# A change to a kernel

A Trainium2 kernel in raw Bass. Each change is traced through the code before it is run; then its result is given, and at the end why.

## The inputs

From the reference program:

~~~python
D_MODEL = 1024
BATCH = 1
SEQ = 1024
DEPTH = 1
DEC_BATCH = 8
DEC_SEQ = 16
PAST_LEN = 256
CHUNK = 64
MIX_WIDTH = D_MODEL
POOL_WIDTH = MIX_WIDTH // 2
POOL_GROUPS = 4
POOL_GROUP_DIM = POOL_WIDTH // POOL_GROUPS
POOL_WINDOWS = (2, 4, 8, 16)
POOL_HIST = max(POOL_WINDOWS) - 1
GMLP_WIDTH = MIX_WIDTH - POOL_WIDTH
GMLP_HEADS = 4
GMLP_HEAD_DIM = GMLP_WIDTH // GMLP_HEADS
GMLP_CHUNK = 128
PEER_HEADS = 8
PEER_NKEYS = 128
PEER_EXPERTS = PEER_NKEYS * PEER_NKEYS
PEER_TOPK = 16
PEER_DKEY = 256
PEER_DHALF = PEER_DKEY // 2
PEER_BLOCK = 256
N_MOD = 6
EPS = 1e-6
kernel_name = "hybrid_pool_gmlp_peer_stream_step"
_drawn_inputs = setup_inputs
def setup_inputs(seed: int = 0) -> dict:
    key = jax.random.key(seed)
    ks = jax.random.split(key, 24)
    f32 = jnp.float32
    nrm = lambda k, shape, s: (jax.random.normal(k, shape, f32) * s).astype(f32)
    D = D_MODEL
    return {
        "x_prompt": nrm(ks[0], (BATCH, SEQ, D), 1.0),
        "x_sample": nrm(ks[1], (DEC_BATCH, DEC_SEQ, D), 1.0),
        "cache_pool": nrm(ks[2], (DEPTH, DEC_BATCH, POOL_HIST, POOL_WIDTH), 1.0),
        "c_prompt": nrm(ks[3], (BATCH, D), 1.0),
        "c_sample": nrm(ks[4], (DEC_BATCH, D), 1.0),
        "w_ada": nrm(ks[5], (DEPTH, D, N_MOD * D), 0.5 * D ** -0.5),
        "b_ada": nrm(ks[6], (DEPTH, N_MOD * D), 0.01),
        "g_norm1": 1.0 + nrm(ks[7], (DEPTH, D), 0.02),
        "w_in": nrm(ks[8], (DEPTH, D, POOL_WIDTH + 2 * GMLP_WIDTH), D ** -0.5),
        "pool_w": nrm(ks[9], (DEPTH, POOL_GROUPS, POOL_GROUP_DIM, POOL_GROUP_DIM), POOL_GROUP_DIM ** -0.5),
        "pool_scale": 1.0 + nrm(ks[10], (DEPTH, POOL_WIDTH), 0.02),
        "gmlp_norm_g": 1.0 + nrm(ks[11], (DEPTH, GMLP_WIDTH), 0.02),
        "gmlp_ws": nrm(ks[12], (DEPTH, GMLP_HEADS, GMLP_CHUNK, GMLP_CHUNK), GMLP_CHUNK ** -0.5),
        "gmlp_bs": nrm(ks[13], (DEPTH, GMLP_HEADS, GMLP_CHUNK), 0.02),
        "w_out": nrm(ks[14], (DEPTH, MIX_WIDTH, D), MIX_WIDTH ** -0.5),
        "g_norm2": 1.0 + nrm(ks[15], (DEPTH, D), 0.02),
        "peer_wq": nrm(ks[16], (DEPTH, D, PEER_HEADS * PEER_DKEY), D ** -0.5),
        "peer_keys": nrm(ks[17], (DEPTH, PEER_HEADS, 2, PEER_NKEYS, PEER_DHALF), PEER_DHALF ** -0.5),
        "peer_u": nrm(ks[18], (DEPTH, PEER_EXPERTS, D), D ** -0.5),
        "peer_v": nrm(ks[19], (DEPTH, PEER_EXPERTS, D), PEER_HEADS ** -0.5),
        "g_final": 1.0 + nrm(ks[20], (D,), 0.02),
    }
def setup_inputs(seed=0):
    import zlib
    import numpy as np
    out = dict(_drawn_inputs(seed))
    spreads = {}
    factors = {'b_ada': 4.083,
     'g_norm1': 2.884,
     'pool_scale': 8.0,
     'gmlp_norm_g': 7.663,
     'gmlp_bs': 22.408,
     'g_norm2': 24.644,
     'g_final': 8.916}
    for name, (base, spread) in spreads.items():
        noise = np.random.default_rng([zlib.crc32(name.encode()), seed]).standard_normal(out[name].shape)
        drawn = base * np.exp(spread * noise) if base else spread * noise
        out[name] = __import__('jax').numpy.asarray(drawn.astype(out[name].dtype))
    for name, factor in factors.items():
        out[name] = (out[name] * factor).astype(out[name].dtype)
    return out
~~~

## The kernel

This version passes the check below. Parts that the changes do not touch are left out, as marked.

~~~python
import concourse.bass as bass
from concourse import mybir
from contextlib import ExitStack
F32 = mybir.dt.float32
F32R = mybir.dt.float32r
BF16 = mybir.dt.bfloat16
U32 = mybir.dt.uint32
ALU = mybir.AluOpType
ACT = mybir.ActivationFunctionType
AX = mybir.AxisListType
P = 128
D = 1024
KD = D // P
HALF = 512
PROMPT_TILES = 8
TILES = 9
STREAMS, STEP = 8, 16
HIST = 15
ZW = 1536
GROUPS = 4
# ... lines 21 to 27 left out
EPS = 1e-6
MODS = 6
SHIFT1, SCALE1, GATE1, SHIFT2, SCALE2, GATE2 = range(MODS)
class Order:
    def __init__(self, eng, sem):
        self.eng, self.sem, self.base, self.n = eng, sem, 0, 0
    def loop(self, base):
        self.base, self.n = base, 0
    def mark(self, ins):
        ins.then_inc(self.sem, 1)
        self.n += 1
    def settle(self):
        self.eng.wait_ge(self.sem, self.base + self.n)
    def then(self, ins):
        self.mark(ins)
        self.settle()
def sems(nc, ctx, stage, names):
    made = {n: ctx.enter_context(nc.semaphore(f"{stage}_{n}")) for n in names.split()}
    return type("Sems", (), made)
def wait(eng, sem, value):
    if not isinstance(value, int) or value > 0:
        eng.wait_ge(sem, value)
def sbuf(nc, ctx, name, shape, dtype=F32):
# ... lines 51 to 58 stand in the diff
        c_rows = sbuf(nc, mem, "c_rows", [NC, D])
        c_silu = sbuf(nc, mem, "c_silu", [NC, D])
        cT = sbuf(nc, mem, "cT", [P, KD, 16])
        ident = sbuf(nc, mem, "ident_a", [P, P])
        selector = sbuf(nc, mem, "selector", [NC, 2, P])
        bias = sbuf(nc, mem, "bias", [NC, MODS * D])
        norm_g = sbuf(nc, mem, "norm_g", [P, 2, D])
        w = [sbuf(nc, mem, f"w_ada{s}", [P, KD, HALF]) for s in range(3)]
        rows = [sbuf(nc, mem, f"mod_row{s}", [NC, HALF]) for s in range(2)]
        spread = sbuf(nc, mem, "mod_spread", [P, 2, MODS, D])
        cT_ps = psum(nc, mem, "cT_ps", [P, KD, 16])
        rows_ps = [psum(nc, mem, f"rows_ps{s}", [NC, HALF]) for s in range(2)]
        spread_ps = [psum(nc, mem, f"spread_ps{s}", [P, 2, HALF]) for s in range(2)]
        w_loaded = [S.w0, S.w1, S.w2]
        w_view = w_ada.rearrange("(k p) n -> p k n", p=P)
        CONSTS = 16 * 5
        block = mem.enter_context(nc.Block())
        @block.sync
        def _(sp):
            sp.dma_start(c_rows[0:1, :], c_prompt).then_inc(S.consts, 16)
            sp.dma_start(c_rows[1:NC, :], c_sample).then_inc(S.consts, 16)
            sp.dma_start(ident[:, :], ident_in).then_inc(S.consts, 16)
            sp.dma_start(selector[:, :, :], selector_in).then_inc(S.consts, 16)
            sp.dma_start(bias[:, :], b_ada.partition_broadcast(NC)).then_inc(S.consts, 16)
            for c in range(CHUNKS):
                if c >= 3:
                    sp.wait_ge(S.rows_ps, c - 2)
                sp.dma_start(w[c % 3][:, :, :], w_view[:, :, c * HALF:(c + 1) * HALF]).then_inc(w_loaded[c % 3], 16)
# ... lines 87 to 92 stand in the diff
            nc.scalar.activation(c_silu[:, :], c_rows[:, :], ACT.Silu).then_inc(S.silu, 1)
            for m in range(MODS):
                act.wait_ge(S.spread, 2 * m + 2)
                act.dma_start(mod_rows[:, m, :, :].rearrange("k p n -> p k n"), spread[:, :, m, :])\
                    .then_inc(S.stored, 16)
            act.wait_ge(S.stored, 16 * MODS)
        @block.vector
        def _(dve):
            dve.wait_ge(S.cT_ps, 1)
            nc.vector.tensor_copy(cT[:, :, 0:NC], cT_ps[:, :, 0:NC]).then_inc(S.cT, 1)
            def finish(c):
                m, half = c // 2, slice(c % 2 * HALF, (c % 2 + 1) * HALF)
                dve.wait_ge(S.spread_ps, c + 1)
                if m in (SCALE1, SCALE2):
                    for kind in range(2):
                        last = nc.vector.scalar_tensor_tensor(
                            out=spread[:, kind, m, half], in0=spread_ps[c % 2][:, kind, :], scalar=1.0,
                            in1=norm_g[:, m // 3, half], op0=ALU.add, op1=ALU.mult)
                else:
                    last = nc.vector.tensor_copy(spread[:, :, m, half], spread_ps[c % 2][:, :, :])
                last.then_inc(S.spread, 1)
# ... lines 114 to 125 left out
        def _(pe):
# ... lines 127 to 132 left out
            def spread_rows(c):
# ... lines 134 to 136 left out
                for kind in range(2):
                    last = nc.tensor.matmul(spread_ps[c % 2][:, kind, :], selector[:, kind, :], rows[c % 2][:, :],
                                            start=True, stop=True)
                last.then_inc(S.spread_ps, 1)
            for c in range(CHUNKS):
                pe.wait_ge(w_loaded[c % 3], (c // 3 + 1) * 16)
                if c >= 2:
                    pe.wait_ge(S.rows, c - 1)
                for k in range(KD):
                    last = nc.tensor.matmul(rows_ps[c % 2][:, :], cT[:, k, 0:NC], w[c % 3][:, k, :],
                                            start=k == 0, stop=k == KD - 1)
                last.then_inc(S.rows_ps, 1)
# ... lines 149 to 164 stand in the diff
        hist = sbuf(nc, mem, "hist", [STREAMS * HIST, HALF])
        pool_w_sb = sbuf(nc, mem, "pool_w_sb", [P, GROUPS, P])
        pool_scale_sb = sbuf(nc, mem, "pool_scale_sb", [P, GROUPS])
        gmlp_g_sb = sbuf(nc, mem, "gmlp_g_sb", [P, HALF])
        ws = sbuf(nc, mem, "ws", [P, 2, GROUPS, P])
        wmT = sbuf(nc, mem, "wmT", [P, 2, GROUPS, P])
# ... lines 171 to 416 stand in the diff
                               "gated_vector gated_pool place_ps placed out0 out1 dve pool")
    HP = HEADS * 2
    WIDE, NARROW = 4, 12
    NW = WIDE * TOPK
    SUMS = NW + NARROW * 4
    with ExitStack() as mem:
        wq_sb = [sbuf(nc, mem, f"wq_sb{b}", [P, KD, HALF]) for b in range(4)]
        keysT = sbuf(nc, mem, "keysT", [P, HP, NKEYS])
        ident = sbuf(nc, mem, "ident_c", [P, P])
        h2T = sbuf(nc, mem, "h2T", [P, KD, P])
        q = sbuf(nc, mem, "q", [P, 4, P])
        qT = sbuf(nc, mem, "qT", [P, HP, P])
# ... lines 429 to 457 left out
        stored = [S.out0, S.out1]
# ... lines 459 to 476 left out
        def periods(eng, choose, place):
            choose(0, True)
            for t in (1,):
                choose(t, True)
                place(t - 1)
            with eng.Fori(2, TILES - 1) as t:
                choose(t, True)
                place(t - 1)
            choose(TILES - 1, False)
            place(TILES - 2)
            place(TILES - 1)
# ... lines 488 to 770 left out
    S = sems(nc, ctx, "exp", "passed consts zero h0 h1 h_split h_used u0 u1 gates vld uT_ps uT_hi uT_lo act_ps gelu "
                             "m m_hi m_lo v_hi v_lo y_ps y_free")
# ... lines 773 to 779 left out
        ident = sbuf(nc, mem, "ident_d", [P, P])
# ... lines 781 to 792 left out
        uT_ps = psum(nc, mem, "uT_ps", [P, KD, P])
# ... lines 794 to 1006 left out
def finishing(nc, ctx, g_final, mod_rows, x1_rows, ff, y_prompt, y_sample):
    S = sems(nc, ctx, "fin", "consts power x0 x1 x_free sumsq mean rstd y0 y1 dve sum")
    with ExitStack() as mem:
        gate2 = sbuf(nc, mem, "gate2", [P, 2, D])
        g = sbuf(nc, mem, "g_final_sb", [P, D])
        power = sbuf(nc, mem, "power_e", [P, 1])
        x1 = [sbuf(nc, mem, f"x1_{s}", [P, D]) for s in range(2)]
        y = [sbuf(nc, mem, f"y{s}", [P, D]) for s in range(2)]
        squares = sbuf(nc, mem, "squares_e", [P, D])
        sumsq = sbuf(nc, mem, "sumsq_e", [P, 1])
        mean = sbuf(nc, mem, "mean_e", [P, 1])
        rstd = sbuf(nc, mem, "rstd_e", [P, 1])
        loaded, stored = [S.x0, S.x1], [S.y0, S.y1]
        block = mem.enter_context(nc.Block())
        def tiles(eng, tile):
            tile(0, 0, 0)
            tile(1, 0, 1)
            with eng.Fori(1, PROMPT_TILES // 2) as i:
                for s in range(2):
                    tile(i * 2 + s, i, s)
            tile(PROMPT_TILES, PROMPT_TILES // 2, 0, sample=True)
# ... lines 1028 to 1031 left out
            def tile(t, i, s, sample=False):
                sp.wait_ge(S.x_free, t + 1)
                sp.dma_start(x1[s][:, :], x1_rows[bass.ds(t, 1), :, :].rearrange("a p d -> p (a d)"))\
                    .then_inc(loaded[s], 16)
# ... lines 1036 to 1041 left out
            def tile(t, i, s, sample=False):
                pool.wait_ge(S.mean, t + 1)
                pool.tensor_tensor(rstd[:, :], mean[:, :], power[:, :], ALU.pow).then_inc(S.rstd, 1)
# ... lines 1045 to 1047 left out
            def tile(t, i, s, sample=False):
                act.wait_ge(S.sum, t + 1)
                nc.scalar.activation(squares[:, :], y[s][:, :], ACT.Square, accum_out=sumsq[:, :]).then_inc(S.sumsq, 1)
                act.wait_ge(S.dve, t * 2 + 2)
                if sample:
                    dst = y_sample.rearrange("b t d -> (b t) d")
                else:
                    dst = y_prompt[0, bass.ds(t * P, P), :]
                act.dma_start(dst, y[s][:, :]).then_inc(stored[s], 16)
# ... lines 1057 to 1060 left out
        def _(dve):
            dve.wait_ge(S.consts, 32)
            def tile(t, i, s, sample=False):
# ... lines 1064 to 1069 left out
                dve.wait_ge(S.sumsq, t + 1)
                nc.vector.tensor_scalar(mean[:, :], sumsq[:, :], 1.0 / D, EPS, ALU.mult, ALU.add).then_inc(S.mean, 1)
                dve.wait_ge(S.sum, t + 1)
                dve.sem_inc(S.x_free, 1)
                dve.wait_ge(S.rstd, t + 1)
                nc.vector.scalar_tensor_tensor(out=y[s][:, :], in0=y[s][:, :], scalar=rstd[:, :], in1=g[:, :],
                                               op0=ALU.mult, op1=ALU.mult).then_inc(S.dve, 1)
            tiles(dve, tile)
def program(nc, a, outs):
    y_prompt, y_sample, pool_prompt_out, pool_sample_out, v_sample_out = outs
    with ExitStack() as ctx:
        mod_rows = nc.dram_tensor("mod_rows", (2, MODS, P, D), F32, kind="Internal").ap()
# ... lines 1082 to 1093 stand in the diff
            finishing(nc, ctx, a["g_final"], mod_rows, x1_rows, ff, y_prompt, y_sample)
_INS = ['x_prompt', 'x_sample', 'cache_pool', 'c_prompt', 'c_sample', 'w_ada', 'b_ada', 'g_norm1', 'w_in', 'pool_w',
        'pool_scale', 'gmlp_norm_g', 'gmlp_ws', 'gmlp_bs', 'w_out', 'g_norm2', 'peer_wq', 'peer_keys', 'peer_u',
        'peer_v', 'g_final']
_OUTS = [(1, 1024, 1024), (8, 16, 1024), (1, 1, 15, 512), (1, 8, 15, 512), (1, 8, 16, 512)]
def _constants():
    import numpy as np
    selector = np.zeros((1 + STREAMS, 2, P), np.float32)
    selector[0, 0, :] = 1
    for t in range(P):
        selector[1 + t // STEP, 1, t] = 1
    bands = np.zeros((P, 5, GROUPS, P), np.float32)
# ... lines 1106 to 1121 left out
def kernel(**inputs):
# ... lines 1123 to 1132 left out
    outs = [nc.dram_tensor(f"out_{i}", shape, F32, kind="ExternalOutput").ap() for i, shape in enumerate(_OUTS)]
# ... lines 1134 to 1136 left out
~~~

## The check

Each version is built for the chip and then run in the instruction-level simulator with its race detector on. The run must end, and the outputs must be finite and agree with the reference within bounds. A version can fail by a data race, a semaphore race, a deadlock, NaN or inf, wrong values, a read of memory that it has not written, or a refusal by the build. The simulator fills memory that was never written with NaN and refuses most reads of bytes that still belong to an earlier tile.

## Change 1, to the kernel above

~~~diff
--- before.py
+++ after.py
@@ -51,8 +51,8 @@
     return ctx.enter_context(nc.sbuf_tensor(name, shape, dtype))
 def psum(nc, ctx, name, shape, dtype=F32):
     return ctx.enter_context(nc.psum_tensor(name, shape, dtype))
-def modulation(nc, ctx, c_prompt, c_sample, w_ada, b_ada, g1, g2, selector_in, ident_in, mod_rows):
-    S = sems(nc, ctx, "mod", "consts silu cT_ps cT w0 w1 w2 rows_ps rows spread_ps spread norm_g stored")
+def modulation(nc, ctx, c_prompt, c_sample, w_ada, b_ada, g1, g2, selector_in, ident_in, w_in, w_in_sb, mod_rows):
+    S = sems(nc, ctx, "mod", "consts silu cT_ps cT w0 w1 w2 rows_ps rows spread_ps spread norm_g stored w_in")
     NC = 1 + STREAMS
     CHUNKS = MODS * D // HALF
     with ExitStack() as mem:
@@ -87,6 +87,10 @@
                 if c == 0:
                     sp.dma_start(norm_g[:, 0, :], g1.partition_broadcast(P)).then_inc(S.norm_g, 16)
                     sp.dma_start(norm_g[:, 1, :], g2.partition_broadcast(P)).then_inc(S.norm_g, 16)
+                if c >= CHUNKS - KD:
+                    k = c - (CHUNKS - KD)
+                    sp.dma_start(w_in_sb[:, k, :], w_in[k * P:(k + 1) * P, :]).then_inc(S.w_in, 16)
+            sp.wait_ge(S.w_in, 16 * KD)
         @block.scalar
         def _(act):
             act.wait_ge(S.consts, CONSTS)
@@ -149,16 +153,27 @@
                 if c:
                     spread_rows(c - 1)
             spread_rows(CHUNKS - 1)
-def mixing(nc, ctx, x_prompt, x_sample, cache_pool, w_in, pool_w, pool_scale, gmlp_g, gmlp_ws, gmlp_bs,
+class Tile:
+    def __init__(self, j, offset=0):
+        self.j, self.offset = j, offset
+        self.n = j * 2 + offset
+        self.half = j + offset // 2
+        self.s = offset % 2
+        known = isinstance(j, int)
+        self.first = known and self.n == 0
+        self.last = self.sample = known and self.n == TILES - 1
+    def after(self, k):
+        return Tile(self.j, self.offset + k)
+def mixing(nc, ctx, x_prompt, x_sample, cache_pool, w_in_sb, pool_w, pool_scale, gmlp_g, gmlp_ws, gmlp_bs,
            w_out, ident_in, bands_in, mod_rows, x1_rows, h2T_tiles, pool_prompt_out, pool_sample_out, v_sample_out):
-    S = sems(nc, ctx, "mix", "passed consts x0 x1 ws_ps ws_sb wm mods sumsq mean rstd h hT_ps hT z_ps zp zu zv "
-                             "vmean vrstd vn gmlp_ps diff diffT pool mixT mix h2T_ps h2T x1_out h2T_out "
-                             "x1_ready outs zero dve")
-    x_loaded = [S.x0, S.x1]
+    S = sems(nc, ctx, "mix", "passed consts early mods_in w_out_in x0 x1 r0 r1 ws_ps ws_sb wm bs_rep zero "
+                             "sumsq mean rstd h_scaled h hT_ps hT z_ps zp zu zv v_squared v_summed vmean vrstd "
+                             "v_scaled vn diff diffT pool pool_mixed gmlp_ps s_biased gmlp_mixed mix mix_read "
+                             "x1_ready sumsq2 mean2 rstd2 h2_scaled h2 h2T_ps h2T x1_out h2T_out outs")
+    x_loaded, r_loaded = [S.x0, S.x1], [S.r0, S.r1]
     with ExitStack() as mem:
-        w_in_sb = sbuf(nc, mem, "w_in_sb", [P, KD, ZW])
         w_out_sb = sbuf(nc, mem, "w_out_sb", [P, KD, D])
-        mods = sbuf(nc, mem, "mods", [P, 5, D])
+        mods = sbuf(nc, mem, "mods", [P, 2, 5, D])
         ident = sbuf(nc, mem, "ident_b", [P, P])
         bands = sbuf(nc, mem, "bands", [P, 5, GROUPS, P])
         BAND_FIRST, BAND_NEXT, BAND_SAMPLE, BAND_BEFORE, BAND_HIST = range(5)
@@ -171,246 +186,397 @@
         bs = sbuf(nc, mem, "bs", [P, 2, GROUPS, P])
         power = sbuf(nc, mem, "power", [P, GROUPS])
         x = [sbuf(nc, mem, f"x_in{s}", [P, D]) for s in range(2)]
-        squares = sbuf(nc, mem, "squares", [P, D])
+        squares = sbuf(nc, mem, "squares", [P, D], BF16)
+        squares2 = sbuf(nc, mem, "squares2", [P, D], BF16)
         sumsq = sbuf(nc, mem, "sumsq", [P, 1])
         mean = sbuf(nc, mem, "mean", [P, 1])
         rstd = sbuf(nc, mem, "rstd", [P, 1])
+        sumsq2 = sbuf(nc, mem, "sumsq2", [P, 1])
+        mean2 = sbuf(nc, mem, "mean2", [P, 1])
+        rstd2 = sbuf(nc, mem, "rstd2", [P, 1])
         h = sbuf(nc, mem, "h", [P, D])
         hT = sbuf(nc, mem, "hT", [P, KD, P])
         p = [sbuf(nc, mem, f"p{s}", [P, HALF]) for s in range(2)]
-        u = sbuf(nc, mem, "u", [P, HALF])
+        uT = sbuf(nc, mem, "uT", [P, GROUPS, P])
         v = sbuf(nc, mem, "v", [P, GROUPS, P])
         vsq = sbuf(nc, mem, "vsq", [P, GROUPS, P])
         vsum = sbuf(nc, mem, "vsum", [P, GROUPS])
         vrstd = sbuf(nc, mem, "vrstd", [P, GROUPS])
+        sT = sbuf(nc, mem, "sT", [P, GROUPS, P])
         diffT = sbuf(nc, mem, "diffT", [P, GROUPS, P])
         mixT = sbuf(nc, mem, "mixT", [P, KD, P])
-        x1 = sbuf(nc, mem, "x1", [P, D])
+        x1 = [sbuf(nc, mem, f"x1_in{s}", [P, D]) for s in range(2)]
+        gated = sbuf(nc, mem, "gated_mix", [P, D])
+        h2 = sbuf(nc, mem, "h2", [P, D])
+        h2T = sbuf(nc, mem, "h2T_b", [P, KD, P])
         t_ps = psum(nc, mem, "t_ps", [P, KD, P])
         z_ps = psum(nc, mem, "z_ps", [P, 3, HALF])
         mix_ps = psum(nc, mem, "mix_ps", [P, 2, HALF])
-        uT_ps, sT_ps = t_ps[:, 0:4, :], t_ps[:, 4:8, :]
-        diff_ps = mix_ps[:, 0, :].rearrange("p (g t) -> p g t", g=GROUPS)
+        diff_ps = psum(nc, mem, "diff_ps", [P, GROUPS, P])
+        sT_ps = mix_ps[:, 0, :].rearrange("p (g t) -> p g t", g=GROUPS)
         pool_ps = mix_ps[:, 1, :].rearrange("p (g t) -> p g t", g=GROUPS)
-        CONSTS = 16 * 19
+        EARLY = 16 * (2 + STREAMS)
+        CONSTS = 16 * 6
         block = mem.enter_context(nc.Block())
-        def tiles(eng, tile):
-            tile(0, 0, 0)
-            tile(1, 0, 1)
-            with eng.Fori(1, PROMPT_TILES // 2) as i:
-                for s in range(2):
-                    tile(i * 2 + s, i, s)
-            tile(PROMPT_TILES, PROMPT_TILES // 2, 0, sample=True)
+        def periods(eng, period):
+            period(Tile(0, 0))
+            period(Tile(0, 1))
+            with eng.Fori(1, 3) as j:
+                period(Tile(j, 0))
+                period(Tile(j, 1))
+            for t in range(6, TILES):
+                period(Tile(3, t - 6))
         @block.sync
         def _(sp):
-            c = S.consts
-            sp.dma_start(w_in_sb[:, :, :], w_in.rearrange("(k p) n -> p k n", p=P)).then_inc(c, 16)
-            sp.dma_start(w_out_sb[:, :, :], w_out.rearrange("(k p) n -> p k n", p=P)).then_inc(c, 16)
-            sp.dma_start(ident[:, :], ident_in).then_inc(c, 16)
-            sp.dma_start(bands[:, :, :, :], bands_in).then_inc(c, 16)
-            sp.dma_start(hist[:, :], cache_pool.rearrange("l b r c -> (l b r) c")).then_inc(c, 16)
-            sp.dma_start(pool_w_sb[:, :, :], pool_w.rearrange("g c d -> c g d")).then_inc(c, 16)
-            sp.dma_start(pool_scale_sb[:, :], pool_scale.rearrange("(g c) -> c g", g=GROUPS),
-                         allow_slow_non_contiguous=True).then_inc(c, 16)
-            sp.dma_start(gmlp_g_sb[:, :], gmlp_g.partition_broadcast(P)).then_inc(c, 16)
-            sp.dma_start(ws[:, 0, :, :], gmlp_ws.rearrange("h i j -> i h j")).then_inc(c, 16)
+            def src(t):
+                if t.sample:
+                    return x_sample.rearrange("b t d -> (b t) d")
+                return x_prompt[0, bass.ds(t.n * P, P), :]
+            def load_x(t):
+                wait(sp, S.h, t.n - 1)
+                sp.dma_start(x[t.s][:, :], src(t)).then_inc(x_loaded[t.s], 16)
+            def load_residual(t):
+                wait(sp, S.h2, t.n - 1)
+                wait(sp, S.x1_out, (t.n - 1) * 16)
+                sp.dma_start(x1[t.s][:, :], src(t)).then_inc(r_loaded[t.s], 16)
+            sp.dma_start(x[0][:, :], src(Tile(0))).then_inc(x_loaded[0], 16)
+            sp.dma_start(mods[:, 0, 0:2, :], mod_rows[0, 0:2, :, :].rearrange("m p n -> p m n"))\
+                .then_inc(S.mods_in, 16)
+            sp.dma_start(ident[:, :], ident_in).then_inc(S.early, 16)
+            sp.dma_start(ws[:, 0, :, :], gmlp_ws.rearrange("h i j -> i h j")).then_inc(S.early, 16)
             sp.wait_ge(S.zero, 1)
             for b in range(STREAMS):
                 span = slice(b * STEP, (b + 1) * STEP)
                 sp.dma_start(ws[span, 1, :, span], gmlp_ws[:, 0:STEP, 0:STEP].rearrange("h i j -> i h j"))\
-                    .then_inc(c, 16)
+                    .then_inc(S.early, 16)
+            sp.dma_start(x[1][:, :], src(Tile(0, 1))).then_inc(x_loaded[1], 16)
+            c = S.consts
             sp.dma_start(bs[:, 0, :, :].rearrange("p h i -> p (h i)"),
                          gmlp_bs.rearrange("h i -> (h i)").partition_broadcast(P)).then_inc(c, 16)
-            sp.dma_start(mods[:, :, :], mod_rows[0, 0:5, :, :].rearrange("m p n -> p m n")).then_inc(c, 16)
-            def tile(t, i, s, sample=False):
-                if not sample:
-                    src = x_prompt[0, bass.ds(t * P, P), :]
-                else:
-                    src = x_sample.rearrange("b t d -> (b t) d")
-                if not (isinstance(t, int) and t < 2):
-                    sp.wait_ge(S.x1_ready, t - 1)
-                sp.dma_start(x[s][:, :], src).then_inc(x_loaded[s], 16)
-            tiles(sp, tile)
-            sp.wait_ge(S.h2T_ps, TILES - 1)
-            sp.dma_start(mods[:, :, :], mod_rows[1, 0:5, :, :].rearrange("m p n -> p m n")).then_inc(S.mods, 16)
+            sp.dma_start(gmlp_g_sb[:, :], gmlp_g.partition_broadcast(P)).then_inc(c, 16)
+            sp.dma_start(pool_w_sb[:, :, :], pool_w.rearrange("g c d -> c g d")).then_inc(c, 16)
+            sp.dma_start(pool_scale_sb[:, :], pool_scale.rearrange("(g c) -> c g", g=GROUPS),
+                         allow_slow_non_contiguous=True).then_inc(c, 16)
+            sp.dma_start(bands[:, :, :, :], bands_in).then_inc(c, 16)
+            sp.dma_start(hist[:, :], cache_pool.rearrange("l b r c -> (l b r) c")).then_inc(c, 16)
+            sp.dma_start(w_out_sb[:, :, :], w_out.rearrange("(k p) n -> p k n", p=P)).then_inc(S.w_out_in, 16)
+            sp.dma_start(mods[:, 0, 2:5, :], mod_rows[0, 2:5, :, :].rearrange("m p n -> p m n"))\
+                .then_inc(S.w_out_in, 16)
+            sp.dma_start(x1[0][:, :], src(Tile(0))).then_inc(r_loaded[0], 16)
+            sp.dma_start(x1[1][:, :], src(Tile(0, 1))).then_inc(r_loaded[1], 16)
+            sp.dma_start(mods[:, 1, :, :], mod_rows[1, 0:5, :, :].rearrange("m p n -> p m n"))\
+                .then_inc(S.mods_in, 16)
+            def period(t):
+                if not (t.last or t.after(1).last):
+                    load_x(t.after(2))
+                if not (t.first or t.last):
+                    load_residual(t.after(1))
+            periods(sp, period)
         @block.gpsimd
         def _(pool):
             pool.memset(ws[:, 1, :, :], 0.0).then_inc(S.zero, 1)
             pool.memset(power[:, :], -0.5).then_inc(S.zero, 1)
+            pool.wait_ge(S.zero, 2)
+            def root(t):
+                pool.wait_ge(S.mean, t.n + 1)
+                pool.tensor_tensor(rstd[:, :], mean[:, :], power[:, 0:1], ALU.pow).then_inc(S.rstd, 1)
+            def head_roots(t):
+                pool.wait_ge(S.vmean, t.n + 1)
+                pool.tensor_tensor(vrstd[:, :], vsum[:, :], power[:, :], ALU.pow).then_inc(S.vrstd, 1)
+            def store_x1(t):
+                pool.wait_ge(S.x1_ready, t.n + 1)
+                pool.sem_inc(S.passed, 1)
+                pool.dma_start(x1_rows[bass.ds(t.n, 1), :, :].rearrange("a p d -> p (a d)"), x1[t.s][:, :])\
+                    .then_inc(S.x1_out, 16)
+            def finish(t):
+                pool.wait_ge(S.mean2, t.n + 1)
+                pool.tensor_tensor(rstd2[:, :], mean2[:, :], power[:, 0:1], ALU.pow).then_inc(S.rstd2, 1)
+                store_x1(t)
+            def store_h2T(t):
+                pool.wait_ge(S.h2T, t.n * 2 + 2)
+                pool.sem_inc(S.passed, 1)
+                pool.dma_start(h2T_tiles[bass.ds(t.n, 1), :, :].rearrange("a p d -> p (a d)"),
+                               h2T[:, :, :].rearrange("p k t -> p (k t)")).then_inc(S.h2T_out, 16)
+            def period(t):
+                if not t.first:
+                    finish(t.after(-1))
+                if not (t.last or t.after(1).last):
+                    root(t.after(2))
+                if not t.first:
+                    store_h2T(t.after(-1))
+                if not t.last:
+                    head_roots(t.after(1))
+            root(Tile(0))
             pool.wait_ge(S.ws_sb, 2)
             pool.affine_select(out=wmT[:, :, :, :], in_=wmT[:, :, :, :], compare_op=ALU.is_ge, fill=0.0, base=0,
                                pattern=[[0, 2 * GROUPS], [1, P]], channel_multiplier=-1).then_inc(S.wm, 1)
-            pool.wait_ge(S.zero, 2)
-            def tile(t, i, s, sample=False):
-                pool.wait_ge(S.mean, t * 2 + 1)
-                pool.tensor_tensor(rstd[:, :], mean[:, :], power[:, 0:1], ALU.pow).then_inc(S.rstd, 1)
-                pool.wait_ge(S.vmean, t + 1)
-                pool.tensor_tensor(vrstd[:, :], vsum[:, :], power[:, :], ALU.pow).then_inc(S.vrstd, 1)
-                pool.wait_ge(S.zp, t + 1)
-                if sample:
-                    for b in range(STREAMS):
-                        pool.dma_start(pool_sample_out[0, b, :, :], p[0][b * STEP + 1:(b + 1) * STEP, :])\
-                            .then_inc(S.outs, 16)
-                    pool.wait_ge(S.vn, t + 1)
-                    pool.dma_start(v_sample_out.rearrange("l b t c -> (l b t) c"),
-                                   v[:, :, :].rearrange("p g c -> p (g c)")).then_inc(S.outs, 16)
-                pool.wait_ge(S.mean, t * 2 + 2)
-                pool.tensor_tensor(rstd[:, :], mean[:, :], power[:, 0:1], ALU.pow).then_inc(S.rstd, 1)
-                pool.wait_ge(S.x1_ready, t + 1)
-                pool.sem_inc(S.passed, 1)
-                pool.dma_start(x1_rows[bass.ds(t, 1), :, :].rearrange("a p d -> p (a d)"), x1[:, :])\
-                    .then_inc(S.x1_out, 16)
-                pool.wait_ge(S.h2T, t * 2 + 2)
-                pool.sem_inc(S.passed, 1)
-                pool.dma_start(h2T_tiles[bass.ds(t, 1), :, :].rearrange("a p d -> p (a d)"),
-                               hT[:, :, :].rearrange("p k t -> p (k t)")).then_inc(S.h2T_out, 16)
-            tiles(pool, tile)
+            root(Tile(0, 1))
+            head_roots(Tile(0))
+            periods(pool, period)
+            finish(Tile(0, TILES - 1))
+            pool.wait_ge(S.zp, TILES)
+            for b in range(STREAMS):
+                pool.dma_start(pool_sample_out[0, b, :, :], p[0][b * STEP + 1:(b + 1) * STEP, :]).then_inc(S.outs, 16)
+            pool.wait_ge(S.vn, TILES)
+            pool.dma_start(v_sample_out.rearrange("l b t c -> (l b t) c"),
+                           v[:, :, :].rearrange("p g c -> p (g c)")).then_inc(S.outs, 16)
+            pool.dma_start(pool_prompt_out[0, 0, :, :], p[1][P - HIST:P, :]).then_inc(S.outs, 16)
+            store_h2T(Tile(0, TILES - 1))
             pool.wait_ge(S.x1_out, 16 * TILES)
             pool.wait_ge(S.h2T_out, 16 * TILES)
-            pool.dma_start(pool_prompt_out[0, 0, :, :], p[1][P - HIST:P, :]).then_inc(S.outs, 16)
             pool.wait_ge(S.outs, 16 * (STREAMS + 2))
         @block.scalar
         def _(act):
-            def tile(t, i, s, sample=False):
-                act.wait_ge(x_loaded[s], (i + 1) * 16)
-                wait(act, S.mean, t * 2)
-                nc.scalar.activation(squares[:, :], x[s][:, :], ACT.Square, accum_out=sumsq[:, :]).then_inc(S.sumsq, 1)
-                act.wait_ge(S.hT_ps, t + 1)
-                wait(act, S.h2T_out, t * 16)
+            def square_x(t):
+                act.wait_ge(x_loaded[t.s], (t.half + 1) * 16)
+                wait(act, S.mean, t.n)
+                nc.scalar.activation(squares[:, :], x[t.s][:, :], ACT.Square, accum_out=sumsq[:, :])\
+                    .then_inc(S.sumsq, 1)
+            def square_x1(t):
+                act.wait_ge(S.x1_ready, t.n + 1)
+                wait(act, S.mean2, t.n)
+                nc.scalar.activation(squares2[:, :], x1[t.s][:, :], ACT.Square, accum_out=sumsq2[:, :])\
+                    .then_inc(S.sumsq2, 1)
+            def copy_hT(t):
+                act.wait_ge(S.hT_ps, t.n + 1)
+                wait(act, S.z_ps, t.n * 3)
                 for half in (slice(0, 4), slice(4, 8)):
                     nc.scalar.activation(hT[:, half, :], t_ps[:, half, :], ACT.Copy).then_inc(S.hT, 1)
-                act.wait_ge(S.z_ps, t * 3 + 1)
-                nc.scalar.activation(p[s][:, :], z_ps[:, 0, :], ACT.Copy).then_inc(S.zp, 1)
-                act.wait_ge(S.z_ps, t * 3 + 2)
-                nc.scalar.activation(u[:, :], z_ps[:, 1, :], ACT.Gelu).then_inc(S.zu, 1)
-                act.wait_ge(S.z_ps, t * 3 + 3)
+            def copy_h2T(t):
+                act.wait_ge(S.h2T_ps, t.n + 1)
+                wait(act, S.h2T_out, t.n * 16)
+                for half in (slice(0, 4), slice(4, 8)):
+                    nc.scalar.activation(h2T[:, half, :], t_ps[:, half, :], ACT.Copy).then_inc(S.h2T, 1)
+            def take_p(t):
+                act.wait_ge(S.z_ps, t.n * 3 + 1)
+                nc.scalar.activation(p[t.s][:, :], z_ps[:, 0, :], ACT.Copy).then_inc(S.zp, 1)
+            def take_u(t):
+                act.wait_ge(S.z_ps, t.n * 3 + 2)
+                wait(act, S.gmlp_mixed, t.n)
+                nc.scalar.activation(uT[:, :, :].rearrange("p g t -> p (g t)"), z_ps[:, 1, :], ACT.Gelu)\
+                    .then_inc(S.zu, 1)
+            def take_v(t):
+                act.wait_ge(S.z_ps, t.n * 3 + 3)
                 nc.scalar.activation(v[:, :, :].rearrange("p g c -> p (g c)"), z_ps[:, 2, :], ACT.Gelu)\
                     .then_inc(S.zv, 1)
-                act.wait_ge(S.diff, t + 1)
-                nc.scalar.activation(diffT[:, :, :], diff_ps, ACT.Copy).then_inc(S.diffT, 1)
-                act.wait_ge(S.x1_ready, t + 1)
-                nc.scalar.activation(squares[:, :], x1[:, :], ACT.Square, accum_out=sumsq[:, :]).then_inc(S.sumsq, 1)
-                act.wait_ge(S.h2T_ps, t + 1)
-                for half in (slice(0, 4), slice(4, 8)):
-                    nc.scalar.activation(hT[:, half, :], t_ps[:, half, :], ACT.Copy).then_inc(S.h2T, 1)
-            tiles(act, tile)
+            def period(t):
+                if not t.last:
+                    copy_hT(t.after(1))
+                if not t.first:
+                    square_x1(t.after(-1))
+                act.wait_ge(S.diff, t.n + 1)
+                nc.scalar.activation(diffT[:, :, :], diff_ps[:, :, :], ACT.Copy).then_inc(S.diffT, 1)
+                if not (t.last or t.after(1).last):
+                    square_x(t.after(2))
+                if not t.last:
+                    take_p(t.after(1))
+                    take_u(t.after(1))
+                if not t.first:
+                    copy_h2T(t.after(-1))
+                if not t.last:
+                    take_v(t.after(1))
+            square_x(Tile(0))
+            copy_hT(Tile(0))
+            square_x(Tile(0, 1))
+            take_p(Tile(0))
+            take_u(Tile(0))
+            take_v(Tile(0))
+            periods(act, period)
+            square_x1(Tile(0, TILES - 1))
+            copy_h2T(Tile(0, TILES - 1))
         @block.vector
         def _(dve):
-            own = Order(dve, S.dve)
-            FIRST, PER_TILE = 2, 7
-            dve.wait_ge(S.consts, CONSTS)
-            dve.wait_ge(S.ws_ps, 1)
-            nc.vector.tensor_copy(wmT[:, 0, :, :], t_ps[:, 0:4, :]).then_inc(S.ws_sb, 1)
-            nc.vector.tensor_copy(wmT[:, 1, :, :], t_ps[:, 4:8, :]).then_inc(S.ws_sb, 1)
-            own.mark(nc.vector.tensor_copy(
-                bs[:, 1, :, :].rearrange("p h (b i) -> p h b i", b=STREAMS),
-                bs[:, 0, :, 0:STEP].rearrange("p h (b i) -> p h b i", b=1)
-                .to_broadcast([P, GROUPS, STREAMS, STEP])))
-            own.then(nc.vector.memset(vsq[:, :, :], 0.0))
-            def tile(t, i, s, sample=False):
-                kind = int(sample)
-                own.loop(FIRST + t * PER_TILE)
-                def normed(src, shift, scale, n):
-                    dve.wait_ge(S.sumsq, t * 2 + n)
-                    nc.vector.tensor_scalar(mean[:, :], sumsq[:, :], 1.0 / D, EPS, ALU.mult, ALU.add)\
-                        .then_inc(S.mean, 1)
-                    dve.wait_ge(S.rstd, t * 2 + n)
-                    own.then(nc.vector.scalar_tensor_tensor(out=h[:, :], in0=src, scalar=rstd[:, :],
-                                                            in1=mods[:, scale, :], op0=ALU.mult, op1=ALU.mult))
-                    nc.vector.tensor_tensor(h[:, :], h[:, :], mods[:, shift, :], ALU.add).then_inc(S.h, 1)
-                if sample:
-                    dve.wait_ge(S.mods, 16)
-                wait(dve, S.h2T_ps, t)
-                normed(x[s][:, :], SHIFT1, SCALE1, 1)
-                dve.wait_ge(S.zv, t + 1)
-                own.then(nc.vector.tensor_tensor(vsq[:, :, :], v[:, :, :], v[:, :, :], ALU.mult))
-                own.then(nc.vector.tensor_reduce(vsum[:, :], vsq[:, :, :], AX.X, ALU.add))
-                nc.vector.tensor_scalar(vsum[:, :], vsum[:, :], 1.0 / P, EPS, ALU.mult, ALU.add)\
-                    .then_inc(S.vmean, 1)
-                dve.wait_ge(S.vrstd, t + 1)
-                own.then(nc.vector.tensor_tensor(v[:, :, :], v[:, :, :],
-                                                 vrstd[:, :].rearrange("p (g c) -> p g c", c=1)
-                                                 .to_broadcast([P, GROUPS, P]), ALU.mult))
+            def norm_x(t):
+                kind = int(t.sample)
+                dve.wait_ge(S.sumsq, t.n + 1)
+                nc.vector.tensor_scalar(mean[:, :], sumsq[:, :], 1.0 / D, EPS, ALU.mult, ALU.add).then_inc(S.mean, 1)
+                dve.wait_ge(S.rstd, t.n + 1)
+                wait(dve, S.hT_ps, t.n)
+                nc.vector.scalar_tensor_tensor(out=h[:, :], in0=x[t.s][:, :], scalar=rstd[:, :],
+                                               in1=mods[:, kind, SCALE1, :], op0=ALU.mult, op1=ALU.mult)\
+                    .then_inc(S.h_scaled, 1)
+                dve.wait_ge(S.h_scaled, t.n + 1)
+                nc.vector.tensor_tensor(h[:, :], h[:, :], mods[:, kind, SHIFT1, :], ALU.add).then_inc(S.h, 1)
+            def mean_x1(t):
+                dve.wait_ge(S.sumsq2, t.n + 1)
+                nc.vector.tensor_scalar(mean2[:, :], sumsq2[:, :], 1.0 / D, EPS, ALU.mult, ALU.add)\
+                    .then_inc(S.mean2, 1)
+            def norm_x1(t):
+                kind = int(t.sample)
+                dve.wait_ge(S.rstd2, t.n + 1)
+                wait(dve, S.h2T_ps, t.n)
+                nc.vector.scalar_tensor_tensor(out=h2[:, :], in0=x1[t.s][:, :], scalar=rstd2[:, :],
+                                               in1=mods[:, kind, SCALE2, :], op0=ALU.mult, op1=ALU.mult)\
+                    .then_inc(S.h2_scaled, 1)
+                dve.wait_ge(S.h2_scaled, t.n + 1)
+                nc.vector.tensor_tensor(h2[:, :], h2[:, :], mods[:, kind, SHIFT2, :], ALU.add).then_inc(S.h2, 1)
+            def norm_v(t):
+                dve.wait_ge(S.zv, t.n + 1)
+                nc.vector.tensor_tensor(vsq[:, :, :], v[:, :, :], v[:, :, :], ALU.mult).then_inc(S.v_squared, 1)
+                dve.wait_ge(S.v_squared, t.n + 1)
+                nc.vector.tensor_reduce(vsum[:, :], vsq[:, :, :], AX.X, ALU.add).then_inc(S.v_summed, 1)
+                dve.wait_ge(S.v_summed, t.n + 1)
+                nc.vector.tensor_scalar(vsum[:, :], vsum[:, :], 1.0 / P, EPS, ALU.mult, ALU.add).then_inc(S.vmean, 1)
+                dve.wait_ge(S.vrstd, t.n + 1)
+                nc.vector.tensor_tensor(v[:, :, :], v[:, :, :], vrstd[:, :].rearrange("p (g c) -> p g c", c=1)
+                                        .to_broadcast([P, GROUPS, P]), ALU.mult).then_inc(S.v_scaled, 1)
+                dve.wait_ge(S.v_scaled, t.n + 1)
                 nc.vector.tensor_tensor(v[:, :, :], v[:, :, :],
                                         gmlp_g_sb[:, :].rearrange("p (g c) -> p g c", g=GROUPS), ALU.mult)\
                     .then_inc(S.vn, 1)
-                dve.wait_ge(S.gmlp_ps, t + 1)
-                own.then(nc.vector.tensor_tensor(vsq[:, :, :], sT_ps, bs[:, kind, :, :], ALU.add))
-                nc.vector.tensor_tensor(mixT[:, 4:8, :], uT_ps, vsq[:, :, :], ALU.mult).then_inc(S.mixT, 1)
-                dve.wait_ge(S.pool, t + 1)
-                nc.vector.tensor_tensor(mixT[:, 0:4, :], pool_ps,
-                                        pool_scale_sb[:, :].rearrange("p (g c) -> p g c", c=1)
-                                        .to_broadcast([P, GROUPS, P]), ALU.mult).then_inc(S.mixT, 1)
-                dve.wait_ge(S.mix, t + 1)
-                wait(dve, S.x1_out, t * 16)
-                own.then(nc.vector.tensor_tensor(x1[:, :], mix_ps[:, :, :].rearrange("p a n -> p (a n)"),
-                                                 mods[:, GATE1, :], ALU.mult))
-                nc.vector.tensor_tensor(x1[:, :], x1[:, :], x[s][:, :], ALU.add).then_inc(S.x1_ready, 1)
-                dve.wait_ge(S.x1_ready, t + 1)
-                normed(x1[:, :], SHIFT2, SCALE2, 2)
-                assert own.n == PER_TILE, own.n
-            tiles(dve, tile)
+            def mix_gmlp(t):
+                dve.wait_ge(S.gmlp_ps, t.n + 1)
+                nc.vector.tensor_tensor(sT[:, :, :], sT_ps, bs[:, int(t.sample), :, :], ALU.add)\
+                    .then_inc(S.s_biased, 1)
+                dve.wait_ge(S.s_biased, t.n + 1)
+                dve.wait_ge(S.zu, t.n + 1)
+                nc.vector.tensor_tensor(mixT[:, 4:8, :], uT[:, :, :], sT[:, :, :], ALU.mult).then_inc(S.gmlp_mixed, 1)
+            def mix_pool(t):
+                dve.wait_ge(S.pool, t.n + 1)
+                nc.vector.tensor_tensor(mixT[:, 0:4, :], pool_ps, pool_scale_sb[:, :]
+                                        .rearrange("p (g c) -> p g c", c=1).to_broadcast([P, GROUPS, P]), ALU.mult)\
+                    .then_inc(S.pool_mixed, 1)
+            def add_mix(t):
+                dve.wait_ge(S.mix, t.n + 1)
+                nc.vector.tensor_tensor(gated[:, :], mix_ps[:, :, :].rearrange("p a n -> p (a n)"),
+                                        mods[:, int(t.sample), GATE1, :], ALU.mult).then_inc(S.mix_read, 1)
+                dve.wait_ge(S.mix_read, t.n + 1)
+                dve.wait_ge(r_loaded[t.s], (t.half + 1) * 16)
+                nc.vector.tensor_tensor(x1[t.s][:, :], x1[t.s][:, :], gated[:, :], ALU.add).then_inc(S.x1_ready, 1)
+            def period(t):
+                if not t.first:
+                    add_mix(t.after(-1))
+                mix_gmlp(t)
+                if not t.first:
+                    mean_x1(t.after(-1))
+                mix_pool(t)
+                if not t.first:
+                    norm_x1(t.after(-1))
+                if not (t.last or t.after(1).last):
+                    norm_x(t.after(2))
+                if not t.last:
+                    norm_v(t.after(1))
+            dve.wait_ge(S.mods_in, 16)
+            norm_x(Tile(0))
+            dve.wait_ge(S.ws_ps, 1)
+            nc.vector.tensor_copy(wmT[:, 0, :, :], z_ps[:, 0, :].rearrange("p (g t) -> p g t", g=GROUPS))\
+                .then_inc(S.ws_sb, 1)
+            nc.vector.tensor_copy(wmT[:, 1, :, :], z_ps[:, 1, :].rearrange("p (g t) -> p g t", g=GROUPS))\
+                .then_inc(S.ws_sb, 1)
+            norm_x(Tile(0, 1))
+            dve.wait_ge(S.consts, CONSTS)
+            nc.vector.tensor_copy(bs[:, 1, :, :].rearrange("p h (b i) -> p h b i", b=STREAMS),
+                                  bs[:, 0, :, 0:STEP].rearrange("p h (b i) -> p h b i", b=1)
+                                  .to_broadcast([P, GROUPS, STREAMS, STEP])).then_inc(S.bs_rep, 1)
+            norm_v(Tile(0))
+            dve.wait_ge(S.bs_rep, 1)
+            dve.wait_ge(S.w_out_in, 32)
+            dve.wait_ge(S.mods_in, 32)
+            periods(dve, period)
+            add_mix(Tile(0, TILES - 1))
+            mean_x1(Tile(0, TILES - 1))
+            norm_x1(Tile(0, TILES - 1))
         @block.tensor
         def _(pe):
-            pe.wait_ge(S.consts, CONSTS)
-            for kind in range(2):
-                for g in range(GROUPS):
-                    last = nc.tensor.transpose(t_ps[:, kind * 4 + g, :], ws[:, kind, g, :], ident[:, :])
-            last.then_inc(S.ws_ps, 1)
-            pe.wait_ge(S.wm, 1)
-            def tile(t, i, s, sample=False):
-                pe.wait_ge(S.h, t * 2 + 1)
-                wait(pe, S.h2T, t * 2)
+            def transpose_h(t):
+                pe.wait_ge(S.h, t.n + 1)
+                if not (isinstance(t.n, int) and t.n < 3):
+                    pe.wait_ge(S.h2T, (t.n - 2) * 2)
                 for k in range(KD):
                     last = nc.tensor.transpose(t_ps[:, k, :], h[:, k * P:(k + 1) * P], ident[:, :])
                 last.then_inc(S.hT_ps, 1)
-                pe.wait_ge(S.hT, t * 2 + 2)
-                for b in range(3):
-                    for k in range(KD):
+            def project(t, b):
+                if b == 0:
+                    pe.wait_ge(S.hT, t.n * 2 + 2)
+                wait(pe, (S.zp, S.zu, S.zv)[b], t.n)
+                for k in range(KD):
+                    if b != 1:
                         last = nc.tensor.matmul(z_ps[:, b, :], hT[:, k, :], w_in_sb[:, k, b * HALF:(b + 1) * HALF],
                                                 start=k == 0, stop=k == KD - 1)
-                    last.then_inc(S.z_ps, 1)
-                pe.wait_ge(S.zp, t + 1)
-                now = BAND_SAMPLE if sample else BAND_NEXT
-                before = bands[:, BAND_BEFORE]
-                rows = p[1 - s]
-                if sample:
-                    before, rows = bands[0:STREAMS * HIST, BAND_HIST], hist
-                first = isinstance(t, int) and t == 0
-                if first:
+                if b == 1:
+                    for g in range(GROUPS):
+                        chan = slice(HALF + g * P, HALF + (g + 1) * P)
+                        for k in range(KD):
+                            last = nc.tensor.matmul(z_ps[:, 1, g * P:(g + 1) * P], w_in_sb[:, k, chan], hT[:, k, :],
+                                                    start=k == 0, stop=k == KD - 1)
+                last.then_inc(S.z_ps, 1)
+            def difference(t):
+                pe.wait_ge(S.zp, t.n + 1)
+                wait(pe, S.diffT, t.n)
+                now, before, rows = BAND_NEXT, bands[:, BAND_BEFORE], p[1 - t.s]
+                if t.sample:
+                    now, before, rows = BAND_SAMPLE, bands[0:STREAMS * HIST, BAND_HIST], hist
+                if t.first:
                     now = BAND_FIRST
                 for g in range(GROUPS):
                     chan = slice(g * P, (g + 1) * P)
-                    last = nc.tensor.matmul(diff_ps[:, g, :], p[s][:, chan], bands[:, now, g, :],
-                                            start=True, stop=first)
-                    if not first:
+                    last = nc.tensor.matmul(diff_ps[:, g, :], p[t.s][:, chan], bands[:, now, g, :],
+                                            start=True, stop=t.first)
+                    if not t.first:
                         last = nc.tensor.matmul(diff_ps[:, g, :], rows[:, chan], before[:, g, :],
                                                 start=False, stop=True)
                 last.then_inc(S.diff, 1)
-                pe.wait_ge(S.zu, t + 1)
+            def mix_tokens(t):
+                pe.wait_ge(S.vn, t.n + 1)
+                wait(pe, S.mix_read, t.n)
                 for g in range(GROUPS):
-                    nc.tensor.transpose(uT_ps[:, g, :], u[:, g * P:(g + 1) * P], ident[:, :])
-                pe.wait_ge(S.diffT, t + 1)
+                    last = nc.tensor.matmul(sT_ps[:, g, :], v[:, g, :], wmT[:, int(t.sample), g, :],
+                                            start=True, stop=True)
+                last.then_inc(S.gmlp_ps, 1)
+            def mix_channels(t):
+                pe.wait_ge(S.diffT, t.n + 1)
                 for g in range(GROUPS):
                     last = nc.tensor.matmul(pool_ps[:, g, :], pool_w_sb[:, g, :], diffT[:, g, :],
                                             start=True, stop=True)
                 last.then_inc(S.pool, 1)
-                pe.wait_ge(S.vn, t + 1)
-                for g in range(GROUPS):
-                    last = nc.tensor.matmul(sT_ps[:, g, :], v[:, g, :], wmT[:, int(sample), g, :],
-                                            start=True, stop=True)
-                last.then_inc(S.gmlp_ps, 1)
-                pe.wait_ge(S.mixT, t * 2 + 2)
+            def transpose_h2(t):
+                pe.wait_ge(S.h2, t.n + 1)
+                if t.last or t.after(1).last:
+                    pe.wait_ge(S.hT, TILES * 2)
+                else:
+                    pe.wait_ge(S.hT, (t.n + 3) * 2)
+                if t.last:
+                    pe.wait_ge(S.h2T, t.n * 2)
+                for k in range(KD):
+                    last = nc.tensor.transpose(t_ps[:, k, :], h2[:, k * P:(k + 1) * P], ident[:, :])
+                last.then_inc(S.h2T_ps, 1)
+            def project_out(t):
+                pe.wait_ge(S.gmlp_mixed, t.n + 1)
+                pe.wait_ge(S.pool_mixed, t.n + 1)
                 for b in range(2):
                     for k in range(KD):
                         last = nc.tensor.matmul(mix_ps[:, b, :], mixT[:, k, :], w_out_sb[:, k, b * HALF:(b + 1) * HALF],
                                                 start=k == 0, stop=k == KD - 1)
                 last.then_inc(S.mix, 1)
-                pe.wait_ge(S.h, t * 2 + 2)
-                for k in range(KD):
-                    last = nc.tensor.transpose(t_ps[:, k, :], h[:, k * P:(k + 1) * P], ident[:, :])
-                last.then_inc(S.h2T_ps, 1)
-            tiles(pe, tile)
+            def period(t):
+                if not t.last:
+                    transpose_h(t.after(1))
+                difference(t)
+                mix_tokens(t)
+                if not t.last:
+                    project(t.after(1), 0)
+                mix_channels(t)
+                if not t.last:
+                    project(t.after(1), 1)
+                if not t.first:
+                    transpose_h2(t.after(-1))
+                if not t.last:
+                    project(t.after(1), 2)
+                project_out(t)
+            pe.wait_ge(S.early, EARLY)
+            for kind in range(2):
+                for g in range(GROUPS):
+                    last = nc.tensor.transpose(z_ps[:, kind, g * P:(g + 1) * P], ws[:, kind, g, :], ident[:, :])
+            last.then_inc(S.ws_ps, 1)
+            transpose_h(Tile(0))
+            pe.wait_ge(S.ws_sb, 2)
+            for b in range(3):
+                project(Tile(0), b)
+            pe.wait_ge(S.wm, 1)
+            pe.wait_ge(S.consts, CONSTS)
+            pe.wait_ge(S.w_out_in, 32)
+            periods(pe, period)
+            transpose_h2(Tile(0, TILES - 1))
 def routing(nc, ctx, wq, keys, ident_in, h2T_tiles, gate_blocks):
     S = sems(nc, ctx, "route", "passed consts wq0 wq1 wq2 wq3 iota h2 keys_ps keysT q_ps q qT_ps qT scores "
                                "scores_used shifted exp gate_ready ranked keyed slotsT_ps slotsT left right_hot "
@@ -1082,12 +1248,13 @@
         x1_rows = nc.dram_tensor("x1_rows", (TILES, P, D), F32, kind="Internal").ap()
         h2T_tiles = nc.dram_tensor("h2T_tiles", (TILES, P, D), F32, kind="Internal").ap()
         gate_blocks = nc.dram_tensor("gate_blocks", (BLOCKS, P, NKEYS, BLOCK), F32, kind="Internal").ap()
-        modulation(nc, ctx, a["c_prompt"], a["c_sample"], a["w_ada"][0], a["b_ada"][0], a["g_norm1"][0],
-                   a["g_norm2"][0], a["selector"], a["identity"], mod_rows)
-        mixing(nc, ctx, a["x_prompt"], a["x_sample"], a["cache_pool"], a["w_in"][0], a["pool_w"][0],
-               a["pool_scale"][0], a["gmlp_norm_g"][0], a["gmlp_ws"][0], a["gmlp_bs"][0], a["w_out"][0],
-               a["identity"], a["bands"], mod_rows, x1_rows, h2T_tiles, pool_prompt_out, pool_sample_out,
-               v_sample_out)
+        with nc.sbuf_tensor("w_in_sb", [P, KD, ZW], F32) as w_in_sb:
+            modulation(nc, ctx, a["c_prompt"], a["c_sample"], a["w_ada"][0], a["b_ada"][0], a["g_norm1"][0],
+                       a["g_norm2"][0], a["selector"], a["identity"], a["w_in"][0], w_in_sb, mod_rows)
+            mixing(nc, ctx, a["x_prompt"], a["x_sample"], a["cache_pool"], w_in_sb, a["pool_w"][0],
+                   a["pool_scale"][0], a["gmlp_norm_g"][0], a["gmlp_ws"][0], a["gmlp_bs"][0], a["w_out"][0],
+                   a["identity"], a["bands"], mod_rows, x1_rows, h2T_tiles, pool_prompt_out, pool_sample_out,
+                   v_sample_out)
         routing(nc, ctx, a["peer_wq"][0], a["peer_keys"][0], a["identity"], h2T_tiles, gate_blocks)
         with nc.sbuf_tensor("ff", [P, TILES, D], F32) as ff:
             experts(nc, ctx, a["peer_u"][0], a["peer_v"][0], a["identity"], h2T_tiles, gate_blocks, ff)
~~~

### Trace

1. Hunks in order.
 - `modulation` gains `w_in`, `w_in_sb` and semaphore `S.w_in`, with eight SP loads at c = 4..11 and a wait for 128.
 - Class `Tile` holds tile indices.
 - `mixing` renames and adds semaphores. `w_in_sb` becomes an argument and `mods` becomes [P, 2, 5, D].
 - `squares` goes to BF16. New buffers are `squares2`, three `…2` statistics, `uT`, `sT`, two `x1`, `gated`, `h2` and `h2T`. `diff_ps` gets its own bank.
 - All five engine programs are rewritten as a skewed pipeline.
 - `program` allocates `w_in_sb` around both stages.

2. Does it fit? The bytes per partition in `mixing`:
 - w_in 49152, w_out 32768, mods 40960, ident 512, bands 10240 make 133632.
 - hist, pool_w and gmlp_g 6144, ws, wmT and bs 12288, x 8192, both squares 4096 make 164352.
 - h, hT and p 12288, uT, v, vsq, sT and diffT 10240, mixT 4096, x1 8192, gated, h2 and h2T 12288 make 211456.
 - Tiny tensors add 88, giving 211544.
 - The limit is about 208 KiB, some 212,800 bytes. The ten tiny tensors would add only a few hundred bytes if padded, so it fits.
 - `modulation` needs 145408 + 49152 = 194560, which fits.
 - PSUM holds t_ps 2, z_ps 3, mix_ps 2 and diff_ps 1, eight banks exactly.

3. Are the `w_in_sb` bytes present before the first `project`? k runs 0..7 for c = 4..11, each [128, 1536]. `sp.wait_ge(S.w_in, 16 * KD)` asks for the full total of 128 before SP leaves the block, and only then does the mixing block begin. The total admits no ambiguity.

4. Index arithmetic. `Tile(0,1).after(1)` has n 2, half 1, s 0. `Tile(j,0).after(-1)` has n 2j-1, half j-1, s 1. The loop covers j = 1, 2, so tiles 2..5, and the unrolled tail is 6, 7, 8. Tile 8 has half 4, s 0, and `last` is true. Loads in periods 0..6 cover tiles 2..8, and residual loads in periods 1..7 cover 2..8. All tiles are loaded once.

5. Can startup lock?
 - ACT squares x0, and DVE raises mean to 1.
 - Pool runs `root(Tile(0))`, and DVE gives h = 1.
 - PE transposes `ws` into z_ps, and DVE copies it to `wmT`.
 - PE transposes h(0) and ACT copies hT. ACT then squares x1, and Pool, past `ws_sb` 2 and the affine select, roots it.
 - PE waits `ws_sb` 2 before writing z_ps. Every wait has an earlier producer, so no cycle appears.

6. Middle period t = 4.
 - PE: `transpose_h(5)` needs h ≥ 6 (DVE period 3) and h2T ≥ 6 (tile 2, ACT period 3).
 - `mix_tokens(4)` needs mix_read ≥ 4, which is `add_mix(3)`, fed by `project_out(3)`.
 - `transpose_h2(3)` needs hT ≥ 12, the copy of tile 5 made at the head of ACT's period.
 - Pool `finish(3)` precedes `root(6)`, in the same order as DVE's `mean_x1(3)`, `norm_x1(3)`, `norm_x(6)`. The order agrees on all queues.

7. Is t_ps safe at the tail? In period 8, `transpose_h2(7)` waits only hT ≥ 18, not h2T ≥ 14. Its wait h2 ≥ 8 depends on rstd2(7), hence on `square_x1(7)`, which ACT runs after `copy_h2T(6)`. The Trainium skill's PSUM page states that ScalarE is strict FIFO, so that increment follows the copy. Tile 8 has its own wait, h2T ≥ 16.

8. Buffer reuse.
 - `take_p(t+1)` overwrites p(t-1) after `S.diff` ≥ t+1, which covers the read of `rows`.
 - hT waits `S.z_ps` ≥ 3n, and uT waits `gmlp_mixed`.
 - v is rewritten after z_ps ≥ 3n+3, a PE instruction later than `mix_tokens(t)`.
 - mixT is rewritten after `add_mix(t-1)` saw `S.mix` = t.
 - sT_ps and pool_ps are written after mix_read, and `project_out` waits both mixed semaphores. PE and DVE are never unordered on one bank of mix_ps.
 - `S.diffT` guards diff_ps.

9. Values. `project(·,1)` swaps operands and gives channels × tokens, the layout that uT needs. The four groups in that bank each finish before the next `start`, so cleared bits harm none. Bank 1 holds 4·128 fp32, exactly 2 KiB. BF16 squares are scratch only, because the sum comes from `accum_out`.

10. Semaphores with several DMAs, first `S.mods_in`. SP issues `mods[:, 0, 0:2, :]` with +16. Later it issues `mods[:, 1, :, :]` on the same `S.mods_in` with +16. Between them SP waits only for `S.zero` ≥ 1. DVE's first wait is `dve.wait_ge(S.mods_in, 16)`, followed by `norm_x(Tile(0))`, which reads SCALE1 and SHIFT1. Is the second DMA ordered after the first one's completion or after DVE's wait? Nothing printed on SP does so: `S.zero` comes from Pool's memset. Both may be in flight, each adding up to sixteen +1 steps, so a value of 16 can mix them. The Trainium skill's DMA page warns of exactly this: two DMAs in flight on one semaphore can satisfy a prefix wait early, and completion is not FIFO per issuing engine. This suspicion stays open and is a fault.

11. `S.consts`, `S.early` and `S.w_out_in` are waited only at totals (96, 160, 32). x0/x1 and r0/r1 loads are reissued only after h or h2 proves the earlier load was consumed.

12. `S.x1_out`. With two x1 buffers, `load_residual(t)` waits (n-1)·16. For n = 4 that is 48, meaning stores 0..2. Store 3 is issued once x1_ready ≥ 4. SP's wait for load 3 required only 32, so stores 2 and 3 may both be in flight, and store 3's increments can help to reach 48. Load 4 could then overwrite x1[0] while store 2 reads it. The old code made DVE wait `t * 16` before writing x1, one store in flight. This is a second instance of the fault. `S.h2T_out` stays single, because `copy_h2T(n)` waits n·16 before the next store can exist.

13. Weighing. Space, banks, queue order, reuse and arithmetic close. What remains is a prefix wait on a shared DMA semaphore, met first at `S.mods_in` 16 and again at `S.x1_out`. The forecast is a semaphore race. The doubt is whether the detector takes DMAs of one queue to finish in order, in which case the version would pass.

Verdict before the run: it fails with a semaphore race (chance of passing: 40 in 100).

### Result

The version failed with a semaphore race.

~~~text
SemaphoreRace: SP (I-392) increments semaphore 117:mix_mods_in from 16 to 32 and is not ordered after DVE (I-798)'s wait for it >= 16, which can be met by SP (I-369) (incremented it to 16) and also by this update: on hardware the wait may pass after either.
~~~

## Trying a fix

Step 10 found this: I-369 and I-392 are the two `mods` loads on `S.mods_in`, I-798 DVE's wait for 16. The second load needs a semaphore read only at its total, and `S.w_out_in` is one. Step 12's `S.x1_out` slip can be cured by keeping one store in flight.

~~~diff
--- before.py
+++ after.py
@@ -266,5 +266,5 @@
             sp.dma_start(x1[1][:, :], src(Tile(0, 1))).then_inc(r_loaded[1], 16)
             sp.dma_start(mods[:, 1, :, :], mod_rows[1, 0:5, :, :].rearrange("m p n -> p m n"))\
-                .then_inc(S.mods_in, 16)
+                .then_inc(S.w_out_in, 16)
             def period(t):
                 if not (t.last or t.after(1).last):
@@ -286,4 +286,5 @@
             def store_x1(t):
                 pool.wait_ge(S.x1_ready, t.n + 1)
+                wait(pool, S.x1_out, t.n * 16)
                 pool.sem_inc(S.passed, 1)
                 pool.dma_start(x1_rows[bass.ds(t.n, 1), :, :].rearrange("a p d -> p (a d)"), x1[t.s][:, :])\
@@ -471,6 +472,5 @@
             norm_v(Tile(0))
             dve.wait_ge(S.bs_rep, 1)
-            dve.wait_ge(S.w_out_in, 32)
-            dve.wait_ge(S.mods_in, 32)
+            dve.wait_ge(S.w_out_in, 48)
             periods(dve, period)
             add_mix(Tile(0, TILES - 1))
@@ -575,5 +575,5 @@
             pe.wait_ge(S.wm, 1)
             pe.wait_ge(S.consts, CONSTS)
-            pe.wait_ge(S.w_out_in, 32)
+            pe.wait_ge(S.w_out_in, 48)
             periods(pe, period)
             transpose_h2(Tile(0, TILES - 1))
~~~

`S.mods_in` now has one increment of 16. `S.w_out_in` has three, and both readers wait for 48. Pool issues store n only after n·16 on `S.x1_out`, so its increment follows everything that SP's wait for the next residual load counts. No memory or semaphore is added, and Pool waits only for stores that it has already issued, so no cycle arises. A fault hidden elsewhere in the rewritten queues is the remaining risk. Chance of passing: 83 in 100.

The patched version passed the check.

The pass confirms that moving the sample load to `S.w_out_in`, awaited at 48, removes the reported race; the patched version was not run on a chip. By the code the patch cures it. A semaphore read only at its total is one cure, not the only one: the second load could also stay on `S.mods_in` if SP issued it after DVE's wait or after the first load's full count. PE now also waits for a `mods` load that it does not read, and successive `x1` stores no longer overlap. No run tested Pool's new `S.x1_out` wait alone, so its need is not proven by a run.

## Why change 1 failed

A wait for a count below a DMA semaphore's total is safe only where each increment that it does not count is ordered after the wait, or after the increments that it counts. The message applies the first half of that rule, and the Trainium skill's page on DMA explains why, with two DMAs in flight on one semaphore, a wait for the first one's count can pass before its data has landed.

Before the change the prompt's `mods` load was counted in `S.consts`, awaited at its total, and the sample's load had `S.mods` to itself.

On a chip, the engines' partial increments from both loads can add to 16 while part of SHIFT1 or SCALE1 is stale. The large loads between the two make this unlikely in time, but nothing excludes it (not run).

The trace in hindsight. The forecast was right, and step 10 decided it.

The result settles the doubt in step 13: the checker does not take DMAs issued by SP to complete in issue order.

Step 12's second race, on `S.x1_out`, did not appear in the message, which names one fault only. By the code it stood in the failing version. In the patched version Pool waits for n·16 before it issues store n, so that store's increment follows those that SP's wait for a residual load counts. That is the second half of the rule. Only one `x1` store is then in flight, as before the change, while both `x1` buffers remain.

To carry over. When a change splits one load into an early and a late DMA, or gives a stored buffer a second slot, check every wait below a DMA semaphore's final count. Find what holds back the next DMA on that semaphore until the wait has passed, or until the increments that the wait counts have arrived.
